# Ordering and pacing of the layer-A head attention steps against the projection pairs that feed them

A Trainium2 kernel in Tile, reviewed for correctness before it was run.

## The reference

~~~python
import math
import jax
import jax.numpy as jnp
from jax import lax
import numpy as np
D_MODEL = 2048
BATCH = 1
SEQ = 512
DEPTH = 2
CHUNK = 64
N_META = 16
ROPE_THETA = 500000.0
NORM_EPS = 1e-5
N_A_LAYERS = DEPTH // 2
N_B_LAYERS = DEPTH - N_A_LAYERS
A_HEADS = 8
A_HEAD_DIM = D_MODEL // (2 * A_HEADS)
A_ROT = A_HEAD_DIM // 4
A_QBLOCK = 128
B_HEAD_DIM = 64
B_Q_HEADS = D_MODEL // B_HEAD_DIM
B_KV_HEADS = 4
B_GROUP = B_Q_HEADS // B_KV_HEADS
B_ROT = B_HEAD_DIM // 4
WINDOW = 128
WINDOW_CHUNKS = WINDOW // CHUNK
kernel_name = "hybrid_diffattn_yoco_swa_sinks"
def rms_norm(x, g):
    xf = x.astype(jnp.float32)
    y = xf * lax.rsqrt(jnp.mean(xf * xf, axis=-1, keepdims=True) + NORM_EPS)
    return (y * g.astype(jnp.float32)).astype(x.dtype)
def chunk_ids(pos):
    return jnp.where(pos < N_META, 0, (pos - N_META) // CHUNK + 1)
def rope_tables(pos, rot):
    inv = ROPE_THETA ** (-jnp.arange(0, rot, 2, dtype=jnp.float32) / rot)
    ang = pos.astype(jnp.float32)[:, None] * inv[None, :]
    return jnp.cos(ang), jnp.sin(ang)
def partial_rope(x, cos, sin):
    half = cos.shape[-1]
    c = cos[None, :, None, :].astype(x.dtype)
    s = sin[None, :, None, :].astype(x.dtype)
    x1 = x[..., :half]
    x2 = x[..., half:2 * half]
    return jnp.concatenate([x1 * c - x2 * s, x2 * c + x1 * s, x[..., 2 * half:]], axis=-1)
def diff_attention(q, k, v, lam, cid):
    L = q.shape[1]
    scale = A_HEAD_DIM ** -0.5
    outs = []
    for s in range(0, L, A_QBLOCK):
        e = min(L, s + A_QBLOCK)
        kend = min(L, e + CHUNK)
        sc = jnp.einsum('bqhd,bkhd->bhqk', q[:, s:e], k[:, :kend]).astype(jnp.float32) * scale
        mask = cid[None, :kend] <= cid[s:e, None]
        sc = jnp.where(mask[None, None], sc, -jnp.inf)
        p = jax.nn.softmax(sc, axis=-1)
        p = p.reshape(p.shape[0], A_HEADS, 2, e - s, kend)
        w = p[:, :, 0] - lam * p[:, :, 1]
        outs.append(jnp.einsum('bhqk,bkhd->bqhd', w.astype(v.dtype), v[:, :kend]))
    return jnp.concatenate(outs, axis=1)
def diff_attn_layer(x, norm_g, w_in, w_out, lq1, lk1, lq2, lk2, subln_g, lambda_init, cos, sin, cid):
    B, L, _ = x.shape
    h = rms_norm(x, norm_g)
    q, k, v, gate = jnp.split(h @ w_in, 4, axis=-1)
    q = partial_rope(q.reshape(B, L, 2 * A_HEADS, A_HEAD_DIM), cos, sin)
    k = partial_rope(k.reshape(B, L, 2 * A_HEADS, A_HEAD_DIM), cos, sin)
    v = v.reshape(B, L, A_HEADS, 2 * A_HEAD_DIM)
    f32 = jnp.float32
    lam = (jnp.exp(jnp.sum(lq1.astype(f32) * lk1.astype(f32)))
           - jnp.exp(jnp.sum(lq2.astype(f32) * lk2.astype(f32))) + lambda_init)
    o = diff_attention(q, k, v, lam, cid)
    o = rms_norm(o, subln_g) * (1.0 - lambda_init)
    o = o.reshape(B, L, D_MODEL) * jax.nn.silu(gate)
    return x + o @ w_out
def shared_kv(x, kv_norm, w_kv, cos, sin):
    B, L, _ = x.shape
    k, v = jnp.split(rms_norm(x, kv_norm) @ w_kv, 2, axis=-1)
    k = partial_rope(k.reshape(B, L, B_KV_HEADS, B_HEAD_DIM), cos, sin)
    v = v.reshape(B, L, B_KV_HEADS, B_HEAD_DIM)
    return k, v
def sink_softmax(sc, sink):
    m = jnp.maximum(jnp.max(sc, axis=-1, keepdims=True), sink)
    e = jnp.exp(sc - m)
    return e / (jnp.sum(e, axis=-1, keepdims=True) + jnp.exp(sink - m))
def swa_sink_attention(q, k, v, sinks):
    B, L = q.shape[:2]
    S = L - N_META
    NC = S // CHUNK
    scale = B_HEAD_DIM ** -0.5
    sink = sinks.astype(jnp.float32).reshape(B_KV_HEADS, B_GROUP)
    qm = q[:, :N_META].reshape(B, N_META, B_KV_HEADS, B_GROUP, B_HEAD_DIM)
    km, vm = k[:, :N_META], v[:, :N_META]
    sm = jnp.einsum('bqkgd,bskd->bkgqs', qm, km).astype(jnp.float32) * scale
    pm = sink_softmax(sm, sink[None, :, :, None, None])
    om = jnp.einsum('bkgqs,bskd->bqkgd', pm.astype(v.dtype), vm).reshape(B, N_META, D_MODEL)
    qr = q[:, N_META:].reshape(B, NC, CHUNK, B_KV_HEADS, B_GROUP, B_HEAD_DIM)
    kr = k[:, N_META:].reshape(B, NC, CHUNK, B_KV_HEADS, B_HEAD_DIM)
    vr = v[:, N_META:].reshape(B, NC, CHUNK, B_KV_HEADS, B_HEAD_DIM)
    pad = ((0, 0), (WINDOW_CHUNKS, 0), (0, 0), (0, 0), (0, 0))
    kp, vp = jnp.pad(kr, pad), jnp.pad(vr, pad)
    kb = jnp.concatenate([kp[:, j:j + NC] for j in range(WINDOW_CHUNKS + 1)], axis=2)
    vb = jnp.concatenate([vp[:, j:j + NC] for j in range(WINDOW_CHUNKS + 1)], axis=2)
    meta_shape = (B, NC, N_META, B_KV_HEADS, B_HEAD_DIM)
    kb = jnp.concatenate([jnp.broadcast_to(km[:, None], meta_shape), kb], axis=2)
    vb = jnp.concatenate([jnp.broadcast_to(vm[:, None], meta_shape), vb], axis=2)
    band_chunk = jnp.arange(NC)[:, None] - WINDOW_CHUNKS + jnp.arange(WINDOW_CHUNKS + 1)[None, :]
    valid = jnp.concatenate([jnp.ones((NC, N_META), dtype=bool),
                             jnp.repeat(band_chunk >= 0, CHUNK, axis=1)], axis=1)
    sr = jnp.einsum('bnqkgd,bnskd->bnkgqs', qr, kb).astype(jnp.float32) * scale
    sr = jnp.where(valid[None, :, None, None, None, :], sr, -jnp.inf)
    pr = sink_softmax(sr, sink[None, None, :, :, None, None])
    orr = jnp.einsum('bnkgqs,bnskd->bnqkgd', pr.astype(v.dtype), vb).reshape(B, S, D_MODEL)
    return jnp.concatenate([om, orr], axis=1)
def swa_layer(x, norm_g, w_in, w_out, sinks, k_sh, v_sh, cos, sin):
    B, L, _ = x.shape
    q, gate = jnp.split(rms_norm(x, norm_g) @ w_in, 2, axis=-1)
    q = partial_rope(q.reshape(B, L, B_Q_HEADS, B_HEAD_DIM), cos, sin)
    o = swa_sink_attention(q, k_sh, v_sh, sinks)
    return x + (o * jax.nn.silu(gate)) @ w_out
def setup_inputs(seed: int = 0) -> dict:
    key = jax.random.key(seed)
    ks = jax.random.split(key, 17)
    D = D_MODEL
    def nrm(k, shape, s):
        return jax.random.normal(k, shape, jnp.float32) * s
    return {
        'x': nrm(ks[0], (BATCH, SEQ, D), 1.0),
        'meta_tokens': nrm(ks[1], (N_META, D), 1.0),
        'a_norm': 1.0 + nrm(ks[2], (N_A_LAYERS, D), 0.02),
        'a_w_in': nrm(ks[3], (N_A_LAYERS, D, 4 * D), D ** -0.5),
        'a_w_out': nrm(ks[4], (N_A_LAYERS, D, D), D ** -0.5),
        'a_lambda_q1': nrm(ks[5], (N_A_LAYERS, A_HEAD_DIM), 0.1),
        'a_lambda_k1': nrm(ks[6], (N_A_LAYERS, A_HEAD_DIM), 0.1),
        'a_lambda_q2': nrm(ks[7], (N_A_LAYERS, A_HEAD_DIM), 0.1),
        'a_lambda_k2': nrm(ks[8], (N_A_LAYERS, A_HEAD_DIM), 0.1),
        'a_subln': 1.0 + nrm(ks[9], (N_A_LAYERS, 2 * A_HEAD_DIM), 0.02),
        'kv_norm': 1.0 + nrm(ks[10], (D,), 0.02),
        'w_kv': nrm(ks[11], (D, 2 * B_KV_HEADS * B_HEAD_DIM), D ** -0.5),
        'b_norm': 1.0 + nrm(ks[12], (N_B_LAYERS, D), 0.02),
        'b_w_in': nrm(ks[13], (N_B_LAYERS, D, 2 * D), D ** -0.5),
        'b_w_out': nrm(ks[14], (N_B_LAYERS, D, D), D ** -0.5),
        'b_sinks': nrm(ks[15], (N_B_LAYERS, B_Q_HEADS), 0.5),
        'final_norm': 1.0 + nrm(ks[16], (D,), 0.02),
    }
def reference(x, meta_tokens, a_norm, a_w_in, a_w_out, a_lambda_q1, a_lambda_k1, a_lambda_q2,
              a_lambda_k2, a_subln, kv_norm, w_kv, b_norm, b_w_in, b_w_out, b_sinks, final_norm):
    B = x.shape[0]
    meta = jnp.broadcast_to(meta_tokens.astype(x.dtype)[None], (B, N_META, D_MODEL))
    h = jnp.concatenate([meta, x], axis=1)
    L = h.shape[1]
    pos = jnp.arange(L, dtype=jnp.int32)
    cid = chunk_ids(pos)
    cos_a, sin_a = rope_tables(pos, A_ROT)
    cos_b, sin_b = rope_tables(pos, B_ROT)
    k_sh = v_sh = None
    for i in range(DEPTH):
        if i < N_A_LAYERS:
            lambda_init = 0.8 - 0.6 * math.exp(-0.3 * i)
            h = diff_attn_layer(h, a_norm[i], a_w_in[i], a_w_out[i], a_lambda_q1[i], a_lambda_k1[i],
                                a_lambda_q2[i], a_lambda_k2[i], a_subln[i], lambda_init,
                                cos_a, sin_a, cid)
        else:
            if i == N_A_LAYERS:
                k_sh, v_sh = shared_kv(h, kv_norm, w_kv, cos_b, sin_b)
            j = i - N_A_LAYERS
            h = swa_layer(h, b_norm[j], b_w_in[j], b_w_out[j], b_sinks[j], k_sh, v_sh, cos_b, sin_b)
    return rms_norm(h, final_norm)[:, N_META:]
_drawn_inputs = setup_inputs
def setup_inputs(seed=0):
    import zlib
    import numpy as np
    out = dict(_drawn_inputs(seed))
    spreads = {}
    factors = {'a_norm': 3.201,
     'a_lambda_k2': 4.411,
     'a_subln': 6.301,
     'kv_norm': 8.0,
     'b_norm': 8.0,
     'b_sinks': 8.0,
     'final_norm': 2.906}
    for name, (base, spread) in spreads.items():
        noise = np.random.default_rng([zlib.crc32(name.encode()), seed]).standard_normal(out[name].shape)
        drawn = base * np.exp(spread * noise) if base else spread * noise
        out[name] = jnp.asarray(drawn.astype(out[name].dtype))
    for name, factor in factors.items():
        out[name] = (out[name] * factor).astype(out[name].dtype)
    return out
~~~

## The kernel before

This version produced NaN or inf:

~~~text
NonfiniteError: qkv_dram3_82 has 50688 nan elements, 100%
~~~

Parts that the change does not touch are left out, as marked.

~~~python
from collections import deque
from contextlib import ExitStack
import numpy as np
import concourse.bass as bass
from concourse import mybir
F32 = mybir.dt.float32
F32R = mybir.dt.float32r
AF = mybir.ActivationFunctionType
ALU = mybir.AluOpType
AX = mybir.AxisListType
D = 2048
SEQ = 512
META = 16
L = SEQ + META
KT = D // 128
HALF = L // 2
EPS = 1e-5
LAMBDA_INIT = 0.8 - 0.6
THETA = 500000.0
NEG = -1e30
G_A, G_KV, G_B, G_F, G_SUB, G_LAM = 0, 16, 32, 48, 64, 66
T_GATE_A, T_OUT_A, T_KV, T_Q_B, T_GATE_B, T_OUT_B, N_TILES = 48, 64, 80, 84, 100, 116, 132
class Quads:
    def __init__(self, places):
        self.idle = list(places)
    def get(self, shape, dtype, name):
        place = self.idle.pop(0)
        return place[0].tile(shape, dtype, name=name, tag=place[1]), place
    def free(self, *tags):
        self.idle.extend(tags)
def trunk(tc, xT, w, vecs, sinks, rope, ident_in, out):
    nc = tc.nc
    ctx = ExitStack()
    pool = lambda name, bufs, **kw: ctx.enter_context(tc.tile_pool(name=name, bufs=bufs, **kw))
# ... lines 35 to 39 left out
    psum = lambda name, bufs: ps.enter_context(tc.tile_pool(name=name, bufs=bufs, space=bass.MemoryType.PSUM))
    psS, psT = psum("psS", 1), psum("psT", 2)
    pa = ExitStack()
    psP = pa.enter_context(tc.tile_pool(name="psP", bufs=1, space=bass.MemoryType.PSUM))
    steps = deque()
    rate = [0.0, 0.0]
    Q = Quads([(quad, f"Q{i}") for i in range(17)])
    act, dve, pl, pe = nc.scalar, nc.vector, nc.gpsimd, nc.tensor
# ... lines 48 to 53 left out
    ident = cst.tile([128, 128], F32, name="ident")
    vec = cst.tile([128, 70], F32, name="vec")
    snk = cst.tile([128, 16], F32, name="snk")
    ones_r = cst.tile([128, 128], F32R, name="ones_r")
    ones = f(ones_r)
    epst = cst.tile([128, 1], F32, name="epst")
    rstd = cst.tile([128, L], F32, name="rstd")
    CR = cst.tile([128, L], F32, name="CR")
    SR = cst.tile([128, L], F32, name="SR")
# ... lines 63 to 65 left out
    lam = cst.tile([128, 1], F32, name="lam")
    subg = cst.tile([128, 2], F32, name="subg")
    raws = [0]
    def wsplit(raw, place=None, sign=1.0):
        if place is None:
            hi = wp.tile([128, 1024], F32R, tag="whi", name="whi", bufs=3)
            lo = wp.tile([128, 1024], F32R, tag="wlo", name="wlo", bufs=2)
# ... lines 73 to 80 left out
    def wunit(m, half, place=None):
        with tc.high_priority():
            raw = wp.tile([128, 1024], F32, tag=f"raw{raws[0] % 3}", name="raw")
# ... lines 84 to 86 left out
    def advance():
        while steps:
            try:
                next(steps[0])
# ... lines 91 to 94 left out
    def drain():
        while advance():
            pass
    def tick(n):
        rate[1] += rate[0] * n
        while rate[1] >= 1.0:
            rate[1] -= 1.0
            advance()
    def proj(m, hi, lo, cols):
        acc = psA.tile([128, len(cols), 512], F32, tag="acc", name="acc")
# ... lines 105 to 119 left out
    FULL = ((0, HALF), (HALF, HALF))
    REAL = ((0, SEQ),)
    def two(ap):
        return ap.rearrange("p (a b) -> p a b", a=2)
    def tmp(name, n=L):
        return tp.tile([128, L], F32, tag="t", name=name)[:, 0:n]
    def etmp(tag, name):
        return ep.tile([128, L], F32, tag=tag, name=name)
# ... lines 128 to 130 left out
    def rms(parts, dst, spare):
        n = dst.shape[1]
        ss = psS.tile([128, 2, 512], F32, tag="S", name="ss")
# ... lines 134 to 159 left out
    ap = pA.enter_context(tc.tile_pool(name="ap", bufs=1))
    warm = sm.tile([128, 1], F32, name="warm", bufs=1)
    act.activation(warm, epst, AF.Exp)
    wx = pA.enter_context(tc.tile_pool(name="wx", bufs=1))
    ld = pA.enter_context(tc.tile_pool(name="ld", bufs=2))
    ep = pA.enter_context(tc.tile_pool(name="ep", bufs=1))
    po5 = ap.tile([128, 5, L], F32, name="po5")
# ... lines 167 to 178 left out
    T = (slice(0, HALF), slice(HALF, L))
# ... lines 180 to 192 left out
    ssx = SumSq(
        L, lambda i: etmp(("e0y", "rr")[i], f"ssx{i}"), lambda k: ld.tile([128, L], F32, tag="ld", name="sqx")
# ... lines 195 to 201 left out
    def norm_a():
        dve.tensor_tensor(out=ssx.acc[0], in0=ssx.acc[0], in1=ssx.acc[1], op=ALU.add)
        va, vb = (ld.tile([128, L], F32, tag="ld", name=n) for n in ("va", "vb"))
        rms(ssx.acc[0:1], rstd, (va, vb))
        tables(0, 1.0, 128, etmp("rr", "ropec"), ld.tile([128, L], F32, tag="ld", name="ropes"))
        t = psT.tile([128, 512], F32, tag="T", name="Tr")
# ... lines 208 to 212 left out
        t = psT.tile([128, 512], F32, tag="T", name="Tr")
# ... lines 214 to 251 left out
    class Pair:
        def __init__(self, m):
            self.m, self.wr = m, {}
        def load(self, *names):
            for n in names:
# ... lines 257 to 259 left out
                t = self.wr[n] = p.tile([128, 1024], F32, tag=tag, name=f"r{n}", bufs=1)
# ... lines 261 to 268 left out
                    d, e = ("a", "s1") if i == 1 else ("b", "a")
                    dve.tensor_tensor(out=r[d], in0=r[d], in1=r[e], op=ALU.add)
                return hl
        def results(self):
            self.e = [etmp("e0x" if self.m % 4 == 0 else "e0y", "e0"), None]
    ORDER = (1, 2, 6, 5, 7, 3, 4)
    BANK = {1: "B", 6: "B", 7: "B", 4: "B", 5: "C", 3: "C", 2: "D"}
    def bank(tag):
        return psP.tile([128, 512], F32, tag=tag, name=tag, bufs=2 if tag == "B" else 1)[:, 0:HALF]
    def passes(o, x, i, first, last):
        hi, lo = x
        for part in (((hi, fh[i]), (hi, fl[i])), ((lo, fh[i]),)):
            for k in range(8):
                ws = slice(k * 128, k * 128 + 128)
                for a, b in part:
                    pe.matmul(
                        o, lhsT=a[:, ws], rhs=b[:, k, :], start=(first and k == 0 and b is fh[i] and a is hi),
                        stop=(last and k == 7 and a is lo), skip_group_check=True,
                    )
            tick(0.5)
    def product(p, i):
        x = p.form(i)
        b = BANK[i]
        if i in (1, 5, 2):
            setattr(p, b, bank(b))
        o = getattr(p, b)
        passes(o, x, i, i in (1, 5, 2), True)
        t0, t1 = T
        add = lambda e: dve.tensor_tensor(out=e, in0=o, in1=e, op=ALU.add)
        if i == 1:
            p.results()
            act.activation(p.e[0][:, t0], o, AF.Copy, scale=-1.0)
        elif i == 6:
            act.activation(p.e[0][:, t1], o, AF.Copy, scale=-1.0)
        elif i == 2:
            add(p.e[0][:, t0])
        elif i == 5:
            p.e[1] = etmp("e1", "e1")
            act.activation(p.e[1][:, t1], o, AF.Copy, scale=-1.0)
        elif i == 7:
            add(p.e[1][:, t1])
        elif i == 3:
            add(p.e[0][:, t1])
        elif i == 4:
            act.activation(p.e[1][:, t0], o, AF.Copy)
    def plain(p, units):
        for t in range(2):
            o = [bank("B"), bank("BCD"[t + 1])] if t == 0 else [bank("B"), bank("D")]
            for half in range(2):
                x = units.pop((t, half), None) or wunit(p.m + t, half)
                for k8, part in [(k, q) for q in (0, 1) for k in range(8)]:
                    ws = slice(k8 * 128, k8 * 128 + 128)
                    for s, i in enumerate(((1, 0), (2, 3))[half]):
                        for a, b in (((x[0], fh[i]), (x[0], fl[i])), ((x[1], fh[i]),))[part]:
                            pe.matmul(
                                o[s], lhsT=a[:, ws], rhs=b[:, k8, :],
                                start=(half == 0 and k8 == 0 and a is x[0] and b is fh[i]),
                                stop=(half == 1 and k8 == 7 and part == 1), skip_group_check=True,
                            )
                    if k8 in (3, 7):
                        tick(0.25)
            if t == 0:
                p.results()
            else:
                p.e[1] = etmp("e1", "e1")
            for s in range(2):
                act.activation(p.e[t][:, T[s]], o[s], AF.Copy)
    PAIRS = [Pair(2 * j) for j in range(32)]
    PLAIN = 3
    units, wtags = {}, []
    def w_in(t, half):
        place, tag = Q.get([128, 2, 1024], F32R, f"wu{t}{half}")
        units[t, half] = wunit(t, half, place)
        wtags.append(tag)
    x_in(0)
    w_in(0, 0)
    x_in(1, 2, 3)
    w_in(1, 0)
    x_in(4, 5, 6, 7)
    w_in(0, 1)
    x_in(8, 9, 10, 11)
    w_in(1, 1)
    x_in(12, 13, 14, 15)
    nc.sync.dma_start(ident, ident_in)
    nc.sync.dma_start(snk, sinks)
    lp = sm.tile([128, 2], F32, name="lp", bufs=1)
    dve.tensor_tensor(out=lp[:, 0:1], in0=vec[:, G_LAM : G_LAM + 1], in1=vec[:, G_LAM + 1 : G_LAM + 2], op=ALU.mult)
    dve.tensor_tensor(out=lp[:, 1:2], in0=vec[:, G_LAM + 2 : G_LAM + 3], in1=vec[:, G_LAM + 3 : G_LAM + 4], op=ALU.mult)
    lps = psT.tile([128, 512], F32, tag="T", name="lps")
    pe.matmul(lps[:, 0:2], lhsT=ones, rhs=lp, start=True, stop=True)
    le = sm.tile([128, 2], F32, name="le", bufs=1)
    act.activation(le, lps[:, 0:2], AF.Exp)
    dve.tensor_tensor(out=lam, in0=le[:, 0:1], in1=le[:, 1:2], op=ALU.subtract)
    dve.tensor_scalar(out=lam, in0=lam, scalar1=LAMBDA_INIT, scalar2=None, op0=ALU.add)
    dve.tensor_scalar(
        out=subg, in0=vec[:, G_SUB : G_SUB + 2], scalar1=(1.0 - LAMBDA_INIT) * 0.5, scalar2=None, op0=ALU.mult
    )
    wTm = ap.tile([80, 272], F32R, name="wTm")
    vmh = ap.tile([80, 2, 128], F32R, name="vm")
    rcol = ap.tile([128, 5], F32, name="rcol")
    dve.memset(f(wTm), 0.0)
    dve.memset(f(vmh), 0.0)
    done = [0]
    def finish_qk(p, h, i0):
        for i, t in enumerate(p.e):
            if i0 + i == 0:
                r = etmp("rr", "rr")
                dve.stream_shuffle(out=r, in_=t, mask=[(j + 16) % 32 for j in range(32)])
                dve.tensor_tensor(out=t, in0=t, in1=CR, op=ALU.mult)
                dve.tensor_tensor(out=r, in0=r, in1=SR, op=ALU.mult)
                dve.tensor_tensor(out=t, in0=t, in1=r, op=ALU.add)
            else:
                dve.tensor_tensor(out=t, in0=t, in1=rstd, op=ALU.mult)
            pl.dma_start(qkv_dram[h][128 * (i0 + i) : 128 * (i0 + i) + 128], t)
    def finish_v(p, h):
        for i, t in enumerate(p.e):
            pl.dma_start(qkv_dram[h][512 + 128 * i : 640 + 128 * i], t)
    def v_rows(h, dt, vq):
        raw = ld.tile([128, L], F32, tag="ld", name="ldv")
        nc.scalar.dma_start(raw, qkv_dram[h][512 + 128 * dt : 640 + 128 * dt])
        T = psT.tile([128, 512], F32, tag="T", name="Tv")
        for j in range(4):
            transpose(T[:, 128 * j : 128 * j + 128], raw[:, META + 128 * j : META + 128 * j + 128])
        Tm = psT.tile([128, 512], F32, tag="T", name="Tvm")
        transpose(Tm[0:16, 0:128], raw[:, 0:META])
        vr = ld.tile([128, L], F32, tag="ld", name="vr")
        for j in range(4):
            act.activation(vr[:, 128 * j : 128 * j + 128], T[:, 128 * j : 128 * j + 128], AF.Copy, scale=rcol[:, j : j + 1])
        act.activation(vq[:, dt, 0:SEQ], vr[:, 0:SEQ], AF.Copy)
        dve.tensor_tensor(out=vq[:, 2 + dt, 0:SEQ], in0=vr[:, 0:SEQ], in1=f(vq[:, dt, 0:SEQ]), op=ALU.subtract)
        rm = rcol[0:16, 4:5]
        act.activation(vmh[0:16, dt, :], Tm[0:16, 0:128], AF.Copy, scale=rm)
        act.activation(vmh[64:80, dt, :], Tm[0:16, 0:128], AF.Copy, scale=rm)
        dve.scalar_tensor_tensor(
            out=vmh[32:48, dt, :], in0=Tm[0:16, 0:128], scalar=rm, in1=f(vmh[0:16, dt, :]), op0=ALU.mult, op1=ALU.subtract
        )
    def scores(S, qh, ql, m, q0, n, nsplit):
        step = n // nsplit
        for s in range(nsplit):
            k0 = s * step
            o = S[:, s, 0:step] if nsplit > 1 else S[:, m, 0:n]
            ks = slice(k0, k0 + step)
            qs = slice(q0, q0 + 128)
            pe.matmul(o, lhsT=qh[:, m, qs], rhs=qh[:, 2 + m, ks], start=True, stop=False)
            pe.matmul(o, lhsT=qh[:, m, qs], rhs=ql[:, 2 + m, ks], start=False, stop=False)
            pe.matmul(o, lhsT=ql[:, m, qs], rhs=qh[:, 2 + m, ks], start=False, stop=True)
    def combine(p, s, n):
        dve.reciprocal(out=s, in_=s)
        dve.tensor_tensor(out=s[:, 1:2], in0=s[:, 1:2], in1=lam[0:n], op=ALU.mult)
        act.activation(p[1], p[1], AF.Copy, scale=s[:, 1:2])
        dve.scalar_tensor_tensor(out=p[0], in0=p[0], scalar=s[:, 0:1], in1=p[1], op0=ALU.mult, op1=ALU.subtract)
    def head_in(h):
        qh, t1 = Q.get([128, 4, L], F32R, f"qh{h}")
        ql, t2 = Q.get([128, 4, L], F32R, f"ql{h}")
        heads[h] = (qh, ql, t1, t2)
        for i in (0, 2, 1, 3):
            t = ld.tile([128, L], F32, tag="ld", name="ldqk")
            nc.scalar.dma_start(t[0:32], qkv_dram[h][32 * i : 32 * i + 32])
            nc.scalar.dma_start(t[32:128], qkv_dram[h][128 + 96 * i : 224 + 96 * i])
            if i < 2:
                split4(t, 128.0 ** -0.5, qh[:, i, :], ql[:, i, :])
            else:
                act.activation(qh[:, i, :], t, AF.Copy)
                dve.tensor_tensor(out=ql[:, i, :], in0=t, in1=f(qh[:, i, :]), op=ALU.subtract)
            if i == 2:
                yield
    heads = {}
    def heads_attend(h):
        if h == 0:
            yield from head_in(0)
            yield
        qh, ql, *tags = heads.pop(h)
        vq, tv = Q.get([128, 4, L], F32R, f"vq{h}")
        o = po5[:, 3:5, :]
        W = [None, None]
        wt = {}
        def smeta():
            S = psS.tile([128, 2, 512], F32, tag="S", name="Sm")
            k = slice(0, META)
            for m in range(2):
                parts = [(a[:, m, k], b[:, 2 + m, k]) for a in (qh, ql) for b in (qh, ql)]
                for i, (a, b) in enumerate(parts):
                    pe.matmul(S[0:16, m, 0:16], lhsT=f(a), rhs=f(b), start=(i == 0), stop=(i == 3))
            nm = sm.tile([16, 2], F32, tag="nmm", name="nmm")
            dve.tensor_reduce(out=nm, in_=S[0:16, :, 0:16], axis=AX.X, op=ALU.max, negate=True)
            pm = sm.tile([16, 2, 16], F32, tag="pm", name="pm")
            s = sm.tile([16, 2], F32, tag="s_m", name="s_m")
            for m in range(2):
                act.activation(pm[:, m, :], S[0:16, m, 0:16], AF.Exp, bias=nm[:, m : m + 1], accum_out=s[:, m : m + 1])
            combine((pm[:, 0, :], pm[:, 1, :]), s, 16)
            wt["m"] = pm[:, 0, :]
        def srows(i):
            n, q0 = META + 128 * (i + 1), META + 128 * i
            p = [po5[:, i % 2, 0:n], po5[:, 2, 0:n]]
            nm = sm.tile([128, 2], F32, tag="nm", name="nm")
            s = sm.tile([128, 2], F32, tag="s", name="s")
            if i < 3:
                S = psS.tile([128, 2, 512], F32, tag="S", name="S")
                for m in range(2):
                    scores(S, qh, ql, m, q0, n, 1)
                dve.memset(S[0:64, :, n - 64 : n], NEG)
                dve.tensor_reduce(out=nm, in_=S[:, :, 0:n], axis=AX.X, op=ALU.max, negate=True)
                for m in range(2):
                    act.activation(p[m], S[:, m, 0:n], AF.Exp, bias=nm[:, m : m + 1], accum_out=s[:, m : m + 1])
            else:
                for m in range(2):
                    S = psS.tile([128, 2, 512], F32, tag="S", name="S")
                    scores(S, qh, ql, m, q0, n, 2)
                    dve.memset(S[0:64, 1, HALF - 64 : HALF], NEG)
                    dve.tensor_reduce(out=nm[:, m : m + 1], in_=S[:, :, 0:HALF], axis=AX.XY, op=ALU.max, negate=True)
                    act.activation(two(p[m]), S[:, :, 0:HALF], AF.Exp, bias=nm[:, m : m + 1], accum_out=s[:, m : m + 1])
                    if m == 0:
                        yield
            combine(p, s, 128)
            wt[i] = p[0]
        def trows(i):
            if i % 2 == 0:
                W[0] = ap.tile([128, 4, 256], F32R, tag="wh", name="wh")
                W[1] = ap.tile([128, 4, 256], F32R, tag="wl", name="wl")
            T = psT.tile([128, 512], F32, tag="T", name="T")
            for j in range(i + 1):
                transpose(T[:, 128 * j : 128 * j + 128], wt[i][:, META + 128 * j : META + 128 * j + 128])
            c = slice((i % 2) * 128, (i % 2) * 128 + 128)
            Tv = T[:, 0 : 128 * (i + 1)].rearrange("p (j q) -> p j q", q=128)
            act.activation(W[0][:, 0 : i + 1, c], Tv, AF.Copy)
            dve.tensor_tensor(out=W[1][:, 0 : i + 1, c], in0=Tv, in1=f(W[0][:, 0 : i + 1, c]), op=ALU.subtract)
        def tmeta(pair):
            T = psT.tile([128, 512], F32, tag="T", name="Tm")
            for k in range(2):
                transpose(T[0:16, 128 * k : 128 * k + 128], wt[2 * pair + k][:, 0:META])
            n = 256
            if pair == 0:
                transpose(T[0:16, 256:272], wt["m"])
                n = 272
            act.activation(wTm[0:16, 0:n], T[0:16, 0:n], AF.Copy)
            act.activation(wTm[32:48, 0:n], T[0:16, 0:n], AF.Copy)
            dve.tensor_tensor(out=wTm[64:80, 0:n], in0=T[0:16, 0:n], in1=f(wTm[0:16, 0:n]), op=ALU.subtract)
        def pv(pair):
            po = psT.tile([128, 512], F32, tag="T", name="po")
            pov = two(po)
            for dt in range(2):
                for j in range(2 * pair + 2):
                    c0 = 128 if j == 2 * pair + 1 else 0
                    vs = slice(128 * j, 128 * j + 128)
                    for k, (v_, w_) in enumerate(((vq[:, dt, vs], W[0]), (vq[:, 2 + dt, vs], W[0]), (vq[:, dt, vs], W[1]))):
                        pe.matmul(pov[:, dt, c0:256], lhsT=v_, rhs=w_[:, j, c0:256], start=(j == 0 and k == 0), stop=False)
                pe.matmul(pov[:, dt, :], lhsT=vmh[:, dt, :], rhs=wTm[:, 0:256], start=False, stop=True)
            act.activation(o[:, :, META + 256 * pair : META + 256 * pair + 256], pov, AF.Copy)
            if pair == 0:
                pm_ = psT.tile([128, 512], F32, tag="T", name="pom")
                pmv = pm_[:, 0:32].rearrange("p (a b) -> p a b", a=2)
                for dt in range(2):
                    pe.matmul(pmv[:, dt, :], lhsT=vmh[:, dt, :], rhs=wTm[:, 256:272], start=True, stop=True)
                act.activation(o[:, :, 0:META], pmv, AF.Copy)
        yield from srows(0)
        smeta()
        yield
        v_rows(h, 0, vq)
        yield
        yield from srows(1)
        trows(0)
        yield
        v_rows(h, 1, vq)
        yield
        yield from srows(2)
        yield
        trows(1)
        tmeta(0)
        yield
        r3 = srows(3)
        next(r3)
        yield
        pv(0)
        yield from r3
        yield
        trows(2)
        yield
        Q.free(*tags)
        pre = head_in(h + 1) if h < 7 else iter(())
        next(pre, None)
        yield
        trows(3)
        tmeta(1)
        yield
        for _ in pre:
            pass
        yield
        pv(1)
        Q.free(tv)
        sq = [po5[:, dt, :] for dt in range(2)]
        for dt in range(2):
            act.activation(sq[dt], o[:, dt, :], AF.Square)
        pl.tensor_tensor(out=sq[0], in0=sq[0], in1=sq[1], op=ALU.add)
        sqh = ld.tile([128, L], F32R, tag="ld", name="sqh")
        sql = ld.tile([128, L], F32R, tag="ld", name="sql")
        act.activation(sqh, sq[0], AF.Copy)
        dve.tensor_tensor(out=sql, in0=sq[0], in1=f(sqh), op=ALU.subtract)
        yield
        S = psS.tile([128, 2, 512], F32, tag="S", name="Ss")
        for s in range(2):
            for i, a in enumerate((sqh, sql)):
                pe.matmul(S[:, s, 0:HALF], lhsT=ones_r, rhs=a[:, s * HALF : s * HALF + HALF], start=(i == 0), stop=(i == 1))
        rs = po5[:, 2, :]
        act.activation(two(rs), S[:, :, 0:HALF], AF.Sqrt, bias=epst, scale=1.0 / 256)
        dve.reciprocal(out=rs, in_=rs)
        for dt in range(2):
            dve.scalar_tensor_tensor(
                out=o[:, dt, :], in0=o[:, dt, :], scalar=subg[:, dt : dt + 1], in1=rs, op0=ALU.mult, op1=ALU.mult
            )
            pl.dma_start(o_dram[h][dt], o[:, dt, :])
        done[0] = h + 1
        yield
    def finish_gate(p, j):
        while done[0] <= j:
            advance()
        for i, z in enumerate(p.e):
            dve.tensor_tensor(out=z, in0=z, in1=rstd, op=ALU.mult)
            th = etmp("rr", "th")
            act.activation(th, z, AF.Tanh, scale=0.5)
            dve.scalar_tensor_tensor(out=z, in0=th, scalar=1.0, in1=z, op0=ALU.add, op1=ALU.mult)
            oo = ld.tile([128, L], F32, tag="ld", name="ldo")
            nc.scalar.dma_start(oo, o_dram[j][i])
            pl.tensor_tensor(out=z, in0=z, in1=oo, op=ALU.mult)
            if j < 7:
                pl.dma_start(og_dram[j][i], z)
            else:
                split_og(14 + i, z)
    ogh, ogl, ogt = [], [], []
    def split_og(m, src):
        a, b = ogh[m // 4][:, m % 4, :], ogl[m // 4][:, m % 4, :]
        act.activation(a, src, AF.Copy)
        dve.tensor_tensor(out=b, in0=src, in1=f(a), op=ALU.subtract)
    def og_in(q4):
        for l, n in ((ogh, "h"), (ogl, "l")):
            a, t = Q.get([128, 4, L], F32R, f"og{q4}{n}")
            l.append(a), ogt.append(t)
        for m in range(4 * q4, min(4 * q4 + 4, 14)):
            t = ld.tile([128, L], F32, tag="ld", name="ldog")
            nc.scalar.dma_start(t, og_dram[m // 2][m % 2])
            split_og(m, t)
    def finish(j):
        p = PAIRS[j]
        if j >= 24:
            finish_gate(p, j - 24)
        elif j % 3 < 2:
            finish_qk(p, j // 3, 2 * (j % 3))
        else:
            finish_v(p, j // 3)
            steps.append(heads_attend(j // 3))
    for j in range(PLAIN):
        plain(PAIRS[j], units if j == 0 else {})
        if j == 0:
            PAIRS[PLAIN].load("s1", "s3")
            Q.free(*wtags)
            building = build_forms()
            for _ in range(5):
                next(building)
            steps.append(building)
            rate[:] = [1.0, 0.0]
        finish(j)
    for _ in building:
        pass
    if steps[0] is building:
        steps.popleft()
    Q.free(*ft[0])
    PAIRS[PLAIN].load("a", "b", "d")
    rate[:] = [0.74, 0.0]
    for j in range(PLAIN, 32):
        p, q = PAIRS[j], PAIRS[j + 1] if j < 31 else None
        if j == 28:
            drain()
            og_in(0)
        for i in ORDER:
            product(p, i)
            if q:
                q.load(*{6: ("a",), 5: ("s1",), 7: ("s3",), 3: ("b",), 4: ("d",)}.get(i, ()))
            else:
                Q.free(*ft[i])
                if i in (1, 2, 6):
                    og_in({1: 1, 2: 2, 6: 3}[i])
        finish(j)
    drain()
    pA.close()
    pa.close()
    psA = psum("psA", 2)
    tp = pool("tp", 4)
    sq2 = pool("sq2", 1)
    quad2 = pool("quad2", 1)
    X, Y = Q, Quads([(quad2, "Z")])
    def sumsq(n):
        return SumSq(
            n, lambda i: sq2.tile([128, L], F32, tag=f"ss{i}", name=f"ss{i}"),
            lambda k: sq2.tile([128, L], F32, tag="sq", name="sq"),
        )
    def gate_tile(acc, r, o, scale, n, dst=None):
        z, th = tmp("z", n), tmp("th", n)
        av = acc[:, :, 0:HALF] if n == L else acc[:, 0, :]
        v = two if n == L else (lambda x: x)
        dve.tensor_tensor(out=v(z), in0=av, in1=v(r), op=ALU.mult)
        act.activation(th, z, AF.Tanh, scale=0.5)
        if dst is not None:
            dve.scalar_tensor_tensor(out=dst, in0=th, scalar=1.0, in1=z, op0=ALU.add, op1=ALU.mult)
            return
        dve.scalar_tensor_tensor(out=z, in0=th, scalar=1.0, in1=z, op0=ALU.add, op1=ALU.mult)
        if scale != 1.0:
            dve.scalar_tensor_tensor(out=o, in0=z, scalar=scale, in1=o, op0=ALU.mult, op1=ALU.mult)
        else:
            pl.tensor_tensor(out=o, in0=z, in1=o, op=ALU.mult)
    def split_quad(src, P, name, n):
        a, ta = P.get([128, 4, L], F32R, f"{name}h")
        b, tb = P.get([128, 4, L], F32R, f"{name}l")
        for k in range(4):
            act.activation(a[:, k, 0:n], src[:, k, 0:n], AF.Copy)
            dve.tensor_tensor(out=b[:, k, 0:n], in0=src[:, k, 0:n], in1=f(a[:, k, 0:n]), op=ALU.subtract)
        return a, b, (ta, tb)
    kh, kl, ktags = [], [], []
    ss = sumsq(L)
    for m in range(KT):
        if m % 4 == 0:
            a, ta = X.get([128, 4, L], F32R, f"kh{m}")
            b, tb = X.get([128, 4, L], F32R, f"kl{m}")
            kh.append(a), kl.append(b), ktags.extend((ta, tb))
        xr = tmp("xr")
        nc.scalar.dma_start(xr, xT[m])
        acc = proj(T_OUT_A + m, ogh, ogl, FULL)[:, :, 0:HALF]
        dve.tensor_tensor(out=two(xr), in0=acc, in1=two(xr), op=ALU.add)
        nc.scalar.dma_start(h1_dram[m], xr)
        split4(xr, vec[:, G_KV + m : G_KV + m + 1], kh[-1][:, m % 4, :], kl[-1][:, m % 4, :])
        ss.add(xr)
    Y.free(*ogt)
    pB = ExitStack()
    bp = pB.enter_context(tc.tile_pool(name="bp", bufs=1))
    swap = [(j + 8) % 16 if j < 16 else j for j in range(32)]
    kx = [bp.tile([128, 560], F32, name=f"kx{i}") for i in range(2)]
    vx = [bp.tile([128, 560], F32, name=f"vx{i}") for i in range(2)]
    PIECES = ((0, 272, 0), (272, 288, 0), (288, 544, 272), (544, 560, 0))
    hh, hl, htags = [], [], []
    def norm_b():
        dve.tensor_tensor(out=ss.acc[0], in0=ss.acc[0], in1=ss.acc[1], op=ALU.add)
        rms(ss.acc[0:1], rstd, (ss.acc[0], ss.acc[1]))
        tables(1, 64.0 ** -0.25, 128, tmp("ropec"), tmp("ropes"))
        yield
    steps.append(norm_b())
    rate[:] = [1.0, 0.0]
    for i in range(4):
        acc = proj(T_KV + i, kh, kl, FULL)[:, :, 0:HALF]
        a, ta = Y.get([128, 4, L], F32R, f"hh{i}")
        b, tb = Y.get([128, 4, L], F32R, f"hl{i}")
        hh.append(a), hl.append(b), htags.extend((ta, tb))
        for k in range(4):
            m = 4 * i + k
            hr = tmp("hr", SEQ)
            nc.scalar.dma_start(hr, h1_dram[m, :, META:])
            split4(hr, vec[:, G_B + m : G_B + m + 1], a[:, k, 0:SEQ], b[:, k, 0:SEQ])
        t = tmp("kt")
        if i < 2:
            dve.tensor_tensor(out=two(t), in0=acc, in1=two(CR), op=ALU.mult)
            r = tmp("kr")
            dve.stream_shuffle(out=two(r), in_=acc, mask=swap)
            dve.tensor_tensor(out=r, in0=r, in1=SR, op=ALU.mult)
            for a, b, c in PIECES:
                dve.tensor_tensor(out=kx[i][:, a:b], in0=t[:, c : c + b - a], in1=r[:, c : c + b - a], op=ALU.add)
        else:
            dve.tensor_tensor(out=two(t), in0=acc, in1=two(rstd), op=ALU.mult)
            for a, b, c in PIECES:
                act.activation(vx[i - 2][:, a:b], t[:, c : c + b - a], AF.Copy)
    X.free(*ktags)
    ps.close()
    psA, psS, psT = psum("psA2", 2), psum("psS2", 1), psum("psT2", 4)
    pT, pTtag = Y.get([128, 4, 512], F32R, "pT")
    STARTS = (0, 0, 0, 80, 144, 208, 272, 352)
    WIDTHS = (80, 144) + (208,) * 6
    oB, oBtags = [], []
    def group_proj(g):
        qs, qt = [], []
        for rt in range(4):
            if rt % 2 == 0:
                a, ta = X.get([128, 2, 8, 2, 64], F32R, f"qs{g}{rt}")
                qs.append(a), qt.append(ta)
            acc = proj(T_Q_B + 4 * g + rt, hh, hl, REAL)[:, 0, :]
            t, r = tmp("qt", SEQ), tmp("qr", SEQ)
            dve.tensor_tensor(out=t, in0=acc, in1=CR[:, META:], op=ALU.mult)
            dve.stream_shuffle(out=r, in_=acc, mask=swap)
            pl.tensor_tensor(out=r, in0=r, in1=SR[:, META:], op=ALU.mult)
            dve.tensor_tensor(out=t, in0=t, in1=r, op=ALU.add)
            tv = t.rearrange("p (c q) -> p c q", q=64)
            for e in range(2):
                a, b = slice(64 * e, 64 * e + 64), slice(64 - 64 * e, 128 - 64 * e)
                hi, lo = qs[-1][a, rt % 2, :, e, :], qs[-1][b, rt % 2, :, e, :]
                act.activation(hi, tv[a], AF.Copy)
                dve.tensor_tensor(out=lo, in0=tv[a], in1=f(hi), op=ALU.subtract)
        return qs, qt
    def windows(pair):
        va, ta = X.get([128, 8, 2, 128], F32R, f"va{pair}")
        vb, tb = X.get([80, 8, 2, 128], F32R, f"vb{pair}")
        for c4 in range(2):
            for dst, off, k in ((va, 0, 128), (vb, 128, 80)):
                T = psT.tile([128, 512], F32, tag="T", name="Tw")
                for c in range(4):
                    st = STARTS[4 * c4 + c] + off
                    transpose(T[0:k, 128 * c : 128 * c + 128], vx[pair][:, st : st + k])
                Tv = T[0:k].rearrange("p (c g d) -> p c g d", c=4, g=2)
                hi, lo = dst[:, 4 * c4 : 4 * c4 + 4, :, 0:64], dst[:, 4 * c4 : 4 * c4 + 4, :, 64:128]
                act.activation(hi, Tv, AF.Copy)
                dve.tensor_tensor(out=lo, in0=Tv, in1=f(hi), op=ALU.subtract)
        return (va, vb), (ta, tb)
    ps_, parts_, vws, kst, groups = {}, {}, {}, {}, {}
    def keys(g):
        ksh = bp.tile([128, 560], F32R, tag="ksh", name="ksh")
        ksl = bp.tile([128, 560], F32R, tag="ksl", name="ksl")
        rows = slice(64 * (g % 2), 64 * (g % 2) + 64)
        kr = kx[g // 2][rows]
        for a in (0, 64):
            act.activation(ksh[a : a + 64], kr, AF.Copy)
        for a in (0, 64):
            dve.tensor_tensor(out=ksl[a : a + 64], in0=kr, in1=f(ksh[rows]), op=ALU.subtract)
        kst[g] = (ksh, ksl)
    def score(g, c):
        if c == 0:
# ... lines 788 to 792 left out
        S = psS.tile([128, 2, 512], F32, tag="S", name="SB")
# ... lines 794 to 798 left out
        mx = sm.tile([128, 4], F32, tag="mx", name="mx")
        nm = sm.tile([128, 4], F32, tag="nm4", name="nm4")
        es = sm.tile([128, 4], F32, tag="es", name="es")
        s = sm.tile([128, 4], F32, tag="s4", name="s4")
# ... lines 803 to 806 left out
        p = bp.tile([128, 4, 208], F32, tag="p", name="p", bufs=1)
# ... lines 808 to 819 left out
    def turn(g, c):
# ... lines 821 to 824 left out
        for i, (o0, k) in enumerate(((0, ka), (ka, kb))):
            if k == 0:
                continue
            T = psT.tile([128, 512], F32, tag="T", name="TB")
# ... lines 829 to 834 left out
    def value(g, c):
# ... lines 836 to 840 left out
        po = psT.tile([128, 512], F32, tag="T", name="poB")
# ... lines 842 to 844 left out
        up = bp.tile([64, 512], F32, tag="up", name="up", bufs=1)
# ... lines 846 to 852 left out
    PHASES = ((8.01 / 14, 3), (8.01 / 14, 6), (8.01 / 12, 8), (10.01 / 15, 15))
# ... lines 854 to 889 left out
    def split_b(q4):
        a, b, t = split_quad(oB[q4], X, f"pg{q4}", SEQ)
        ogh.append(a), ogl.append(b), ogt.extend(t)
        X.free(oBtags[q4])
    rate[:] = [0.0, 0.0]
    groups[0] = group_proj(0)
    steps.append(attend_b())
    m = 0
    for g, (r, upto) in enumerate(PHASES):
        rate[:] = [r, 0.0]
        if g < 3:
            groups[g + 1] = group_proj(g + 1)
        while m < upto:
            gate_b(m)
            m += 1
        while at[0] < (8 * g + 8 if g < 3 else 34):
            advance()
    for q4 in range(3):
        split_b(q4)
    while m < KT:
        gate_b(m)
        m += 1
# ... lines 912 to 918 left out
    LAST = 2
# ... lines 920 to 939 left out
    for th in range(2):
        c = slice(256 * th, 256 * th + 256)
        sums = psS.tile([128, 2, 512], F32, tag="S", name="sums")[:, 0, 0:256]
        parts = [a[:, c] for a in ss.acc]
        sqt = bp.tile([128, LAST, 256], F32, tag="p", name="sqt")
        for i in range(LAST):
            m = KT - LAST + i
            acc = psT.tile([128, 512], F32, tag="T", name="acct")[:, 0:256]
# ... lines 948 to 990 left out
def kernel(**inputs):
# ... lines 992 to 1024 left out
    args = [nc.dram_tensor(f"in_{k}", v.shape, F32, kind="ExternalInput").ap() for k, v in arrays.items()]
    args.append(nc.dram_tensor("out_0", (D, SEQ), F32, kind="ExternalOutput").ap())
# ... lines 1027 to 1031 left out
~~~

## The change

The attention of each layer-A head is a generator whose steps are woven between the projection products by `tick`. The change adds a counter `made` of finished pairs, so that `head_in(h)` loads a head's q and k, and `heads_attend(h)` its v, only after the pairs that write `qkv_dram[h]` have been emitted. The pace drops from 0.74 to 0.67 steps per product, so that the steps of one head match the three pairs that supply the next one.

~~~diff
--- before.py
+++ after.py
@@ -417,8 +417,10 @@
         dve.tensor_tensor(out=s[:, 1:2], in0=s[:, 1:2], in1=lam[0:n], op=ALU.mult)
         act.activation(p[1], p[1], AF.Copy, scale=s[:, 1:2])
         dve.scalar_tensor_tensor(out=p[0], in0=p[0], scalar=s[:, 0:1], in1=p[1], op0=ALU.mult, op1=ALU.subtract)
     def head_in(h):
+        while made[0] < 3 * h + 2:
+            yield
         qh, t1 = Q.get([128, 4, L], F32R, f"qh{h}")
         ql, t2 = Q.get([128, 4, L], F32R, f"ql{h}")
         heads[h] = (qh, ql, t1, t2)
         for i in (0, 2, 1, 3):
@@ -431,12 +433,14 @@
                 act.activation(qh[:, i, :], t, AF.Copy)
                 dve.tensor_tensor(out=ql[:, i, :], in0=t, in1=f(qh[:, i, :]), op=ALU.subtract)
             if i == 2:
                 yield
-    heads = {}
+    heads, made = {}, [0]
     def heads_attend(h):
         if h == 0:
             yield from head_in(0)
+            yield
+        while made[0] < 3 * h + 3:
             yield
         qh, ql, *tags = heads.pop(h)
         vq, tv = Q.get([128, 4, L], F32R, f"vq{h}")
         o = po5[:, 3:5, :]
@@ -607,8 +611,9 @@
             nc.scalar.dma_start(t, og_dram[m // 2][m % 2])
             split_og(m, t)
     def finish(j):
         p = PAIRS[j]
+        made[0] = j + 1
         if j >= 24:
             finish_gate(p, j - 24)
         elif j % 3 < 2:
             finish_qk(p, j // 3, 2 * (j % 3))
@@ -631,9 +636,9 @@
     if steps[0] is building:
         steps.popleft()
     Q.free(*ft[0])
     PAIRS[PLAIN].load("a", "b", "d")
-    rate[:] = [0.74, 0.0]
+    rate[:] = [0.67, 0.0]
     for j in range(PLAIN, 32):
         p, q = PAIRS[j], PAIRS[j + 1] if j < 31 else None
         if j == 28:
             drain()
~~~

## The check

The check is the build for the chip, then a run in the instruction-level simulator with its race detector on. The run must end, and the outputs must be finite and agree with the reference within bounds. The ways it can end:

A. it passes
B. a data race: two accesses to the same memory (SBUF, PSUM or DRAM) that nothing orders, a PSUM bank conflict among them
C. a semaphore race: a wait that different increments can meet, or an increment or clear that is not ordered with a wait and can change what the wait sees
D. deadlock or hang: instructions wait on each other for ever, whether the build finds the cycle, the simulator stops, or the run times out
E. NaN or inf turns up in an output or on the way
F. wrong values: finite, but they differ from the reference by more than the check allows
G. a read of memory that was never written or still holds another tile's data, or an access out of bounds
H. the build refuses the kernel: no space, an operand or instruction that the hardware rules do not allow, or a check of the builder such as low-precision accumulation
I. the chip stops the program with an error

## The review, before the run

**The fault being repaired.** `head_in` reads rows of `qkv_dram[h]` that `finish_qk` writes for pairs 3h and 3h+1. Tile orders accesses as the code traces them, so a load traced before its store reads unwritten DRAM. At 0.74 a pair gives 5.18 steps. At the end of pair 10 that is floor(41.44) = 41 advances, one of them lost while `steps` was empty. `head_in(3)` is head 2's tenth step, advance 41, so it ran before `finish(10)`. The reported 50688 elements are 96 × 528, the size of one `t[32:128]` load.

**`made`.** `finish(j)` sets `made[0] = j + 1` before it emits the stores. No `tick` or `advance` runs between the two for qk and v pairs. `made >= 3h+2` therefore means both qk stores are traced. The v wait never blocks, because `heads_attend(h)` is appended after `finish_v`. Safe.

**A build loop that cannot end.** `for _ in pre: pass` would spin for ever if `head_in(h+1)` still waited, since nothing raises `made` inside it.
- `passes` ticks 0.5 twice per product, so a pair has 14 half-ticks of 0.335.
- Head 0 has 16 yields and every later head 14. The first `next(pre)` is advance 14h+12 and the loop is advance 14h+14.
- At the end of pair 3h+4 the count is floor(14.07h + 9.38). For h = 6 that is 93, against 96 and 98.

`pre` therefore never waits. When head h is appended, floor(14.07h) is at most the 14h+2 steps available, so no step is lost to an empty queue.

**Slots.**
- Forms 1 to 7 appear to hold 14 of the 17 Q places, leaving three for `qh`, `ql` and `vq`. `Q.free(*tags)` precedes the next `head_in`, and `Q.free(tv)` precedes the next `vq`.
- All 114 steps end in pair 27, so `drain()` at j = 28 finds nothing and `og_in(0)` has its two places.
- `sqh` and `sql` hold both `ld` slots between head steps 13 and 14. The gates at j = 24, 25 and 26 fall after head 7's steps 3, 7 and 12, so none asks for `ld` in that gap.

**PSUM.** S takes two banks, T two, and B, C and D four, eight in all. In `pv` the second `dt` group clears bits only after the first has finished. Safe.

**Lifetime of `po5`.** `srows(i)` puts its weights in `po5[:, i % 2, 0:n]` and records `wt[i] = p[0]`, a view and not a copy. Blocks 0 and 2 therefore share slot 0. The order per head is:
- step 1: `srows(0)` writes slot 0;
- step 3: `srows(1)` writes slot 1, and `trows(0)` reads slot 0 from column META on;
- step 5: `srows(2)` overwrites slot 0, columns 0 to 399;
- step 6: `trows(1)`, then `tmeta(0)`, which transposes `wt[2 * pair + k][:, 0:META]` for k = 0 and 1.

At step 6 `wt[0][:, 0:META]` holds block 2's meta weights. `trows(0)` saved only the real-key columns of block 0, so its meta columns are gone. `wTm[:, 0:128]` then carries the weights of queries 256 rows later, and `pv(0)` adds them to real queries 0 to 127. Every dependency is honoured and every byte is written, so no race, NaN or stale-tile check can see it. `tmeta(1)` is sound: blocks 2 and 3 are both intact at step 11.

**Size of the error.** With `a_norm` scaled by 3.2 the scores have a spread near 10, so the softmax is close to one-hot. For these queries 16 of 80 or 16 of 144 keys are meta, so about 11 to 20 percent of (query, head) results have their main key there and lose it. The sub-norm and gate make attention dominate the residual, so about 128 of 512 rows go far wrong, and their shared k and v carry it into later rows. The earlier NaN would have hidden this.

**Least trusted place:** `tmeta(0)` after `srows(2)`.

A 0.06, B 0.01, C 0.005, D 0.03, E 0.03, F 0.84, G 0.01, H 0.01, I 0.005

Forecast: F

## The result

The version gave wrong values.

~~~text
output 0 (1, 512, 2048): relative error 7.095e-01 (under 2e-2 is asked for); farthest at (0, 23, 2028): -7.6805195808410645 for 10.514824867248535
~~~

## The repair

A later version passed the same check. Against the failing version:

~~~diff
--- before.py
+++ after.py
@@ -72,20 +72,20 @@
             lo = wp.tile([128, 1024], F32R, tag="wlo", name="wlo", bufs=2)
         else:
             hi, lo = place[:, 0, :], place[:, 1, :]
         act.activation(hi, raw, AF.Copy, scale=sign)
         if sign == 1.0:
             dve.tensor_tensor(out=lo, in0=raw, in1=f(hi), op=ALU.subtract)
         else:
             dve.scalar_tensor_tensor(out=lo, in0=raw, scalar=sign, in1=f(hi), op0=ALU.mult, op1=ALU.subtract)
         return hi, lo
-    def wunit(m, half, place=None):
-        with tc.high_priority():
+    def wunit(m, half, place=None, urgent=True):
+        with tc.high_priority() if urgent else ExitStack():
             raw = wp.tile([128, 1024], F32, tag=f"raw{raws[0] % 3}", name="raw")
             raws[0] += 1
             nc.sync.dma_start(raw, w[m, half])
             return wsplit(raw, place)
     def advance():
         while steps:
             try:
                 next(steps[0])
                 return True
@@ -259,25 +259,25 @@
                 tag = {"a": "raw0", "b": "raw1", "d": "raw2"}.get(n, n)
                 t = self.wr[n] = p.tile([128, 1024], F32, tag=tag, name=f"r{n}", bufs=1)
                 nc.sync.dma_start(t, w[self.m + i, half])
                 if n[0] == "s":
                     pl.dma_start(t, w[self.m + 1, 1 if n == "s1" else 0], accum_op=ALU.add)
         def form(self, i):
             r = self.wr
             with tc.high_priority():
                 hl = wsplit(r[{1: "a", 2: "b", 6: "a", 5: "s1", 7: "s3", 3: "b", 4: "d"}[i]], None, -1.0 if i == 1 else 1.0)
-                if i in (1, 6):
-                    d, e = ("a", "s1") if i == 1 else ("b", "a")
+                if i in (5, 2):
+                    d, e = ("a", "s1") if i == 5 else ("b", "a")
                     dve.tensor_tensor(out=r[d], in0=r[d], in1=r[e], op=ALU.add)
                 return hl
         def results(self):
             self.e = [etmp("e0x" if self.m % 4 == 0 else "e0y", "e0"), None]
-    ORDER = (1, 2, 6, 5, 7, 3, 4)
+    ORDER = (1, 5, 6, 2, 7, 3, 4)
     BANK = {1: "B", 6: "B", 7: "B", 4: "B", 5: "C", 3: "C", 2: "D"}
     def bank(tag):
         return psP.tile([128, 512], F32, tag=tag, name=tag, bufs=2 if tag == "B" else 1)[:, 0:HALF]
     def passes(o, x, i, first, last):
         hi, lo = x
         for part in (((hi, fh[i]), (hi, fl[i])), ((lo, fh[i]),)):
             for k in range(8):
                 ws = slice(k * 128, k * 128 + 128)
                 for a, b in part:
@@ -332,19 +332,19 @@
             else:
                 p.e[1] = etmp("e1", "e1")
             for s in range(2):
                 act.activation(p.e[t][:, T[s]], o[s], AF.Copy)
     PAIRS = [Pair(2 * j) for j in range(32)]
     PLAIN = 3
     units, wtags = {}, []
     def w_in(t, half):
         place, tag = Q.get([128, 2, 1024], F32R, f"wu{t}{half}")
-        units[t, half] = wunit(t, half, place)
+        units[t, half] = wunit(t, half, place, False)
         wtags.append(tag)
     x_in(0)
     w_in(0, 0)
     x_in(1, 2, 3)
     w_in(1, 0)
     x_in(4, 5, 6, 7)
     w_in(0, 1)
     x_in(8, 9, 10, 11)
     w_in(1, 1)
@@ -428,32 +428,32 @@
             nc.scalar.dma_start(t[0:32], qkv_dram[h][32 * i : 32 * i + 32])
             nc.scalar.dma_start(t[32:128], qkv_dram[h][128 + 96 * i : 224 + 96 * i])
             if i < 2:
                 split4(t, 128.0 ** -0.5, qh[:, i, :], ql[:, i, :])
             else:
                 act.activation(qh[:, i, :], t, AF.Copy)
                 dve.tensor_tensor(out=ql[:, i, :], in0=t, in1=f(qh[:, i, :]), op=ALU.subtract)
             if i == 2:
                 yield
-    heads, made = {}, [0]
+    heads, made, tails = {}, [0], []
     def heads_attend(h):
         if h == 0:
             yield from head_in(0)
             yield
         while made[0] < 3 * h + 3:
             yield
         qh, ql, *tags = heads.pop(h)
         vq, tv = Q.get([128, 4, L], F32R, f"vq{h}")
         o = po5[:, 3:5, :]
         W = [None, None]
         wt = {}
         def smeta():
-            S = psS.tile([128, 2, 512], F32, tag="S", name="Sm")
+            S = psT.tile([128, 512], F32, tag="T", name="Sm").rearrange("p (a b) -> p a b", a=2)
             k = slice(0, META)
             for m in range(2):
                 parts = [(a[:, m, k], b[:, 2 + m, k]) for a in (qh, ql) for b in (qh, ql)]
                 for i, (a, b) in enumerate(parts):
                     pe.matmul(S[0:16, m, 0:16], lhsT=f(a), rhs=f(b), start=(i == 0), stop=(i == 3))
             nm = sm.tile([16, 2], F32, tag="nmm", name="nmm")
             dve.tensor_reduce(out=nm, in_=S[0:16, :, 0:16], axis=AX.X, op=ALU.max, negate=True)
             pm = sm.tile([16, 2, 16], F32, tag="pm", name="pm")
             s = sm.tile([16, 2], F32, tag="s_m", name="s_m")
@@ -521,100 +521,107 @@
             if pair == 0:
                 pm_ = psT.tile([128, 512], F32, tag="T", name="pom")
                 pmv = pm_[:, 0:32].rearrange("p (a b) -> p a b", a=2)
                 for dt in range(2):
                     pe.matmul(pmv[:, dt, :], lhsT=vmh[:, dt, :], rhs=wTm[:, 256:272], start=True, stop=True)
                 act.activation(o[:, :, 0:META], pmv, AF.Copy)
         yield from srows(0)
         smeta()
         yield
+        if tails:
+            tails.pop()()
+            yield
         v_rows(h, 0, vq)
         yield
         yield from srows(1)
         trows(0)
         yield
         v_rows(h, 1, vq)
         yield
-        yield from srows(2)
-        yield
         trows(1)
         tmeta(0)
+        yield from srows(2)
+        yield
+        pv(0)
         yield
         r3 = srows(3)
         next(r3)
         yield
-        pv(0)
+        trows(2)
+        yield
         yield from r3
-        yield
-        trows(2)
         yield
         Q.free(*tags)
         pre = head_in(h + 1) if h < 7 else iter(())
         next(pre, None)
         yield
+        for _ in pre:
+            yield
         trows(3)
         tmeta(1)
-        yield
-        for _ in pre:
-            pass
         yield
         pv(1)
         Q.free(tv)
         sq = [po5[:, dt, :] for dt in range(2)]
         for dt in range(2):
             act.activation(sq[dt], o[:, dt, :], AF.Square)
         pl.tensor_tensor(out=sq[0], in0=sq[0], in1=sq[1], op=ALU.add)
         sqh = ld.tile([128, L], F32R, tag="ld", name="sqh")
         sql = ld.tile([128, L], F32R, tag="ld", name="sql")
         act.activation(sqh, sq[0], AF.Copy)
         dve.tensor_tensor(out=sql, in0=sq[0], in1=f(sqh), op=ALU.subtract)
-        yield
-        S = psS.tile([128, 2, 512], F32, tag="S", name="Ss")
-        for s in range(2):
-            for i, a in enumerate((sqh, sql)):
-                pe.matmul(S[:, s, 0:HALF], lhsT=ones_r, rhs=a[:, s * HALF : s * HALF + HALF], start=(i == 0), stop=(i == 1))
-        rs = po5[:, 2, :]
-        act.activation(two(rs), S[:, :, 0:HALF], AF.Sqrt, bias=epst, scale=1.0 / 256)
-        dve.reciprocal(out=rs, in_=rs)
-        for dt in range(2):
-            dve.scalar_tensor_tensor(
-                out=o[:, dt, :], in0=o[:, dt, :], scalar=subg[:, dt : dt + 1], in1=rs, op0=ALU.mult, op1=ALU.mult
-            )
-            pl.dma_start(o_dram[h][dt], o[:, dt, :])
-        done[0] = h + 1
-        yield
+        def tail():
+            S = psS.tile([128, 2, 512], F32, tag="S", name="Ss")
+            for s in range(2):
+                for i, a in enumerate((sqh, sql)):
+                    pe.matmul(S[:, s, 0:HALF], lhsT=ones_r, rhs=a[:, s * HALF : s * HALF + HALF], start=(i == 0), stop=(i == 1))
+            rs = etmp("rr", "rs")
+            act.activation(two(rs), S[:, :, 0:HALF], AF.Sqrt, bias=epst, scale=1.0 / 256)
+            dve.reciprocal(out=rs, in_=rs)
+            for dt in range(2):
+                dve.scalar_tensor_tensor(
+                    out=o[:, dt, :], in0=o[:, dt, :], scalar=subg[:, dt : dt + 1], in1=rs, op0=ALU.mult, op1=ALU.mult
+                )
+                pl.dma_start(o_dram[h][dt], o[:, dt, :])
+            done[0] = h + 1
+        tails.append(tail)
+        yield
+        if h == 7:
+            yield
+            tails.pop()()
+            yield
     def finish_gate(p, j):
         while done[0] <= j:
             advance()
         for i, z in enumerate(p.e):
             dve.tensor_tensor(out=z, in0=z, in1=rstd, op=ALU.mult)
             th = etmp("rr", "th")
             act.activation(th, z, AF.Tanh, scale=0.5)
             dve.scalar_tensor_tensor(out=z, in0=th, scalar=1.0, in1=z, op0=ALU.add, op1=ALU.mult)
             oo = ld.tile([128, L], F32, tag="ld", name="ldo")
-            nc.scalar.dma_start(oo, o_dram[j][i])
+            pl.dma_start(oo, o_dram[j][i])
             pl.tensor_tensor(out=z, in0=z, in1=oo, op=ALU.mult)
             if j < 7:
                 pl.dma_start(og_dram[j][i], z)
             else:
                 split_og(14 + i, z)
     ogh, ogl, ogt = [], [], []
     def split_og(m, src):
         a, b = ogh[m // 4][:, m % 4, :], ogl[m // 4][:, m % 4, :]
         act.activation(a, src, AF.Copy)
         dve.tensor_tensor(out=b, in0=src, in1=f(a), op=ALU.subtract)
     def og_in(q4):
         for l, n in ((ogh, "h"), (ogl, "l")):
             a, t = Q.get([128, 4, L], F32R, f"og{q4}{n}")
             l.append(a), ogt.append(t)
         for m in range(4 * q4, min(4 * q4 + 4, 14)):
             t = ld.tile([128, L], F32, tag="ld", name="ldog")
-            nc.scalar.dma_start(t, og_dram[m // 2][m % 2])
+            pl.dma_start(t, og_dram[m // 2][m % 2])
             split_og(m, t)
     def finish(j):
         p = PAIRS[j]
         made[0] = j + 1
         if j >= 24:
             finish_gate(p, j - 24)
         elif j % 3 < 2:
             finish_qk(p, j // 3, 2 * (j % 3))
         else:
@@ -640,23 +647,23 @@
     rate[:] = [0.67, 0.0]
     for j in range(PLAIN, 32):
         p, q = PAIRS[j], PAIRS[j + 1] if j < 31 else None
         if j == 28:
             drain()
             og_in(0)
         for i in ORDER:
             product(p, i)
             if q:
-                q.load(*{6: ("a",), 5: ("s1",), 7: ("s3",), 3: ("b",), 4: ("d",)}.get(i, ()))
+                q.load(*{2: ("a",), 5: ("s1",), 7: ("s3",), 3: ("b",), 4: ("d",)}.get(i, ()))
             else:
                 Q.free(*ft[i])
-                if i in (1, 2, 6):
-                    og_in({1: 1, 2: 2, 6: 3}[i])
+                if i in (1, 5, 6):
+                    og_in({1: 1, 5: 2, 6: 3}[i])
         finish(j)
     drain()
     pA.close()
     pa.close()
     psA = psum("psA", 2)
     tp = pool("tp", 4)
     sq2 = pool("sq2", 1)
     quad2 = pool("quad2", 1)
     X, Y = Q, Quads([(quad2, "Z")])
~~~

## Which parts matter

Each of these was run through the same check:

- only the part of the repair at lines 81 to 269 (from `def wunit(m, half, place=None):`) of the failing version: gave wrong values ("output 0 (1, 512, 2048): relative error 1.406e+00 (under 2e-2 is asked for); farthest at (0, 458, 310): 4.74009895324707 for -15.406877517700195")
- only the part of the repair at lines 437 to 530 (from `heads, made = {}, [0]`) of the failing version: gave wrong values, as before
- only the part of the repair at lines 537 to 548 (from `yield from srows(2)`) of the failing version: passed the check
- only the part of the repair at lines 594 to 653 (from `nc.scalar.dma_start(oo, o_dram[j][i])`) of the failing version: was refused by the build ("IndexError: list index out of range /   line 1033, in kernel: trunk(tc, *args) /   line 653, in trunk: og_in({1: 1, 5: 2, 6: 3}[i])")

## Why

**The fault.** `srows(i)` puts its weights in `po5[:, i % 2, 0:n]` and keeps only a view of them: `wt[i] = p[0]`. Blocks 0 and 2 share slot 0. A block's view is read by two later helpers: `trows(i)` transposes the columns from META on, and `tmeta(pair)` transposes `wt[2 * pair + k][:, 0:META]`.

In the failing version one head runs in this order:
1. `srows(0)` fills slot 0.
2. `srows(1)` fills slot 1, and `trows(0)` reads the real-key columns of slot 0.
3. `yield from srows(2)` refills slot 0. With i = 2, n = 16 + 128 × 3 = 400, so columns 0 to 15 are overwritten too.
4. `trows(1)` reads slot 1, then `tmeta(0)` reads `wt[0][:, 0:META]`. That view now holds block 2's meta weights.

`tmeta(0)` copies them into `wTm[:, 0:128]`, high and low parts alike. `pv(0)` multiplies them into the output of block 0. Each real query 0 to 127 therefore takes the meta-token weights of the query 256 rows later. This happens in every head. All accesses follow code order and all bytes are written and finite, so only the comparison with the reference can notice.

The message agrees. Its farthest element is output row 23, which is position 39, inside block 0 (positions 16 to 143). By the reference's window, wrong rows in the first two chunks can also reach the next two through the shared k and v.

These lines are not in the change. They stand in the earlier version as well, whose run ended on NaN. The change let the run reach the comparison.

**The repair.** The part at lines 537 to 548 passed by itself. It puts `trows(1)` and `tmeta(0)` before `yield from srows(2)`, so block 0's meta weights are read while they are still in slot 0. That is a cure: the values in `wTm` become the right ones.

The same part also moves `pv(0)`, and moves `trows(2)` ahead of the rest of `srows(3)`. No run separates these moves. By the code they are not needed: `pv(0)` reads `W` and `wTm`, and `trows(2)` reads slot 0 while `srows(3)` writes slots 1 and 2. The smallest repair by the code is to move `tmeta(0)` alone ahead of `srows(2)` (not run).

**What has nothing to do with it.**
- The part at 437 to 530, with `smeta` in a `psT` tile and the `tails` hook, left the values wrong as before.
- The part at 81 to 269 gave 1.406. It adds `s1` into `a` at product 5 and `a` into `b` at product 2. `ORDER`, which lies outside that part, still runs 2 and 6 before 5, so product 6 reads `a`, and product 3 reads `b`, without `s1` added.
- The part at 594 to 653 was refused for the same kind of reason. With the old `ORDER`, product 6 precedes 5, so `og_in(3)` runs with only three entries in `ogh`, and `ogh[3]` does not exist.
- The rest, such as the deferred `tail` and the non-urgent `wunit`, is not needed for the pass, since the passing part omits it.

**Not settled.** How the relative error is defined is not shown, so 7.095e-01 is not derived here. No run gives the share of each head or row.

## On a chip

Yes: a chip that follows the same order would add the wrong meta-token weights to the first 128 real queries and return finite wrong results, with nothing to signal it. This rests on the code alone; no run on a chip is shown.

## The review in hindsight

The review was right in letter and cause. The deciding step was to treat `wt[i] = p[0]` as a view, list every writer and reader of `po5` slot 0 in step order, and see that `trows(0)` had saved only the columns from META on before `srows(2)` came back to the slot. The run of lines 537 to 548 alone agrees with the place it trusted least, and row 23 lies in the block it named.

Two points are less firm. The estimate that 11 to 20 percent of the (query, head) results lose their main key is not measured by any run; it was needed only to place the error above the 2e-2 bound. The remark that the error goes "into later rows" could have been bounded from the reference: a chunk looks back two chunks, so output rows 256 to 511 cannot be reached from block 0.

## What to carry to other kernels

Where a step stores a view of a reused slot and later steps read it, list every reader and check that the last one, however small its slice, comes in code order before the next writer of that slot. When generators are rearranged to overlap work, do this for each part of the data separately: here the real-key columns were saved in time and the 16 meta columns were not. Ordering made by the framework keeps the written order, so a wrong order can give clean, finite, wrong numbers. A fix that ends one failure may only let the run reach an older one, so review the untouched lines that now run to the end.
